# A change to a kernel

A Trainium2 kernel in Tile. Each change is traced through the code before it is run; then its result is given, and at the end why.

## The inputs

From the reference program:

~~~python
D_MODEL = 1024
BATCH = 1
SEQ = 1024
DEPTH = 2
HEAD_DIM = 64
ATTN_HEADS = 8
ATTN_KV_HEADS = 2
ATTN_GROUP = ATTN_HEADS // ATTN_KV_HEADS
WINDOW = 128
ATTN_BLOCK = 128
ROPE_THETA = 10000.0
RET_HEADS = 4
RET_DK = 64
RET_DV = 64
RET_CHUNK = 128
GLA_HEADS = 4
GLA_DK = 32
GLA_DV = 64
GLA_CHUNK = 64
GLA_GATE_RANK = 16
GLA_GATE_NORMALIZER = 16.0
EPS = 1e-6
ATTN_W = ATTN_HEADS * HEAD_DIM
RET_W = RET_HEADS * RET_DV
GLA_W = GLA_HEADS * GLA_DV
D_MIX = ATTN_W + RET_W + GLA_W
IN_SIZES = (
    ATTN_HEADS * HEAD_DIM, ATTN_KV_HEADS * HEAD_DIM, ATTN_KV_HEADS * HEAD_DIM, ATTN_W,
    RET_HEADS * RET_DK, RET_HEADS * RET_DK, RET_HEADS * RET_DV, RET_W,
    GLA_HEADS * GLA_DK, GLA_HEADS * GLA_DK, GLA_HEADS * GLA_DV, GLA_W,
    GLA_GATE_RANK,
)
D_IN = sum(IN_SIZES)
IN_SPLITS = [int(s) for s in np.cumsum(IN_SIZES)[:-1]]
kernel_name = "hymba_style_swa_retention_gla_hybrid"
_drawn_inputs = setup_inputs
def setup_inputs(seed: int = 0) -> dict:
    key = jax.random.key(seed)
    ks = jax.random.split(key, 16)
    f32 = jnp.float32
    x = jax.random.normal(ks[0], (BATCH, SEQ, D_MODEL), f32)
    c = jax.random.normal(ks[1], (BATCH, D_MODEL), f32)
    positions = jnp.broadcast_to(jnp.arange(SEQ, dtype=jnp.int32)[None, :], (BATCH, SEQ))
    w_mod = jax.random.normal(ks[2], (DEPTH, D_MODEL, 3 * D_MODEL), f32) * (0.5 * D_MODEL ** -0.5)
    b_mod = jax.random.normal(ks[3], (DEPTH, 3 * D_MODEL), f32) * 0.01
    pre_norm_gain = 1.0 + 0.02 * jax.random.normal(ks[4], (DEPTH, D_MODEL), f32)
    post_norm_gain = 1.0 + 0.02 * jax.random.normal(ks[5], (DEPTH, D_MODEL), f32)
    w_in = jax.random.normal(ks[6], (DEPTH, D_MODEL, D_IN), f32) * (D_MODEL ** -0.5)
    attn_sinks = 0.5 * jax.random.normal(ks[7], (DEPTH, ATTN_HEADS), f32)
    gla_gate_w = jax.random.normal(ks[8], (DEPTH, GLA_GATE_RANK, GLA_HEADS * GLA_DK), f32) * (GLA_GATE_RANK ** -0.5)
    gla_gate_b = 0.01 * jax.random.normal(ks[9], (DEPTH, GLA_HEADS * GLA_DK), f32)
    gla_norm_gain = 1.0 + 0.02 * jax.random.normal(ks[10], (DEPTH, GLA_DV), f32)
    w_out = jax.random.normal(ks[11], (DEPTH, D_MIX, D_MODEL), f32) * (D_MIX ** -0.5)
    return {"x": x, "c": c, "positions": positions, "w_mod": w_mod, "b_mod": b_mod,
            "pre_norm_gain": pre_norm_gain, "post_norm_gain": post_norm_gain, "w_in": w_in,
            "attn_sinks": attn_sinks, "gla_gate_w": gla_gate_w, "gla_gate_b": gla_gate_b,
            "gla_norm_gain": gla_norm_gain, "w_out": w_out}
def setup_inputs(seed=0):
    import zlib
    import numpy as np
    out = dict(_drawn_inputs(seed))
    spreads = {}
    factors = {'b_mod': 2.88,
     'pre_norm_gain': 3.588,
     'post_norm_gain': 6.445,
     'attn_sinks': 22.73,
     'gla_gate_b': 8.0,
     'gla_norm_gain': 8.0}
    for name, (base, spread) in spreads.items():
        noise = np.random.default_rng([zlib.crc32(name.encode()), seed]).standard_normal(out[name].shape)
        drawn = base * np.exp(spread * noise) if base else spread * noise
        out[name] = __import__('jax').numpy.asarray(drawn.astype(out[name].dtype))
    for name, factor in factors.items():
        out[name] = (out[name] * factor).astype(out[name].dtype)
    return out
~~~

## The kernel

This version passes the check below.

~~~python
import math
from contextlib import ExitStack
import numpy as np
import concourse.bass as bass
import concourse.tile as tile
from concourse import bass_utils, mybir
from concourse._compat import with_exitstack
F32 = mybir.dt.float32
F32R = mybir.dt.float32r
I32 = mybir.dt.int32
BF16 = mybir.dt.bfloat16
AF = mybir.ActivationFunctionType
ALU = mybir.AluOpType
AX = mybir.AxisListType
P = 128
D = 1024
S = 1024
DEPTH = 2
NT = S // P
NP_ = NT // 2
KT = D // P
EPS = 1e-6
AQ, AK, AV, AG = 0, 512, 640, 768
RQ, RK, RV, RG = 1280, 1536, 1792, 2048
GQ, GK, GV, GG, GA = 2304, 2432, 2560, 2816, 3072
D_IN = 3088
UNITS = [
    ("kv", AK), ("aq0", AQ), ("aq1", AQ + 256),
    ("gg", GG), ("rg", RG), ("gqk", GQ), ("gv", GV),
    ("rq", RQ), ("rk", RK), ("rv", RV),
    ("ag0", AG), ("ag1", AG + 256),
    ("o0", 0), ("o1", 256), ("o2", 512), ("o3", 768),
]
NU = len(UNITS)
UIDX = {n: i for i, (n, _) in enumerate(UNITS)}
LOG_CLAMP = -24.0
WIDE = ("kv", "gg", "gv", "rv", "o0")
def host_constants():
    f = np.float32
    c = {}
    c["ident"] = np.eye(P, dtype=f)
    i = np.arange(P)
    rope = np.power(f(10000.0), -np.arange(0, 64, 2, dtype=f) / f(64))
    ret = f(1.0) / np.power(f(10000.0), np.arange(32, dtype=f) / f(31))
    freq = np.concatenate([rope, ret]).astype(f)
    c["freq"] = np.broadcast_to(freq, (P, 64)).copy()
    c["causal"] = (i[:, None] <= i[None, :]).astype(f)
    c["mask2"] = ((i[:, None] <= i[None, :]) & (i[:, None] // 32 == i[None, :] // 32)).astype(f)
    c["curmask"] = (i[:, None] >= i[None, :]).astype(np.int32)
    sub = (i % 32) // 8
    c["slotmask"] = (sub[:, None] == np.arange(4)[None, :]).astype(f)
    gam = 1.0 - 2.0 ** (-5.0 - np.arange(4, dtype=np.float64))
    c["qdec"] = (gam[None, :] ** (i[:, None] + 1.0)).astype(f)
    c["kdec"] = (0.125 * gam[None, :] ** (-(i[:, None] + 1.0))).astype(f)
    cd = (gam ** 128.0)
    cdt = np.zeros((P, 2), f)
    for h in range(4):
        cdt[64 * (h % 2):64 * (h % 2) + 64, h // 2] = cd[h]
    c["cdt"] = cdt
    c["ones"] = np.ones((P, P), f)
    u = i[:, None]
    t = i[None, :]
    mats = []
    mats.append(((u >= 32 * (t // 32)) & (u <= t)).astype(f))
    for s in (1, 2, 3):
        mats.append(((u > t) & (u < 32 * s)).astype(f))
    def mid(pos, s, base):
        lo = base + 8 * s + 3
        return (u <= lo).astype(f) + 0.5 * (u == lo + 1)
    base = 32 * (t // 32)
    bcum = (u <= t).astype(f)
    mats.append((bcum - mid(t, sub[None, :], base)).astype(f))
    for s in range(4):
        m = mid(t, s, base) - bcum
        m = np.where((t % 32) < 8 * (s + 1), m, 0.0)
        mats.append(m.astype(f))
    mats.append(bcum.astype(f))
    mats.append((u > t).astype(f))
    c["tmats"] = np.stack(mats, 1)
    return c
CONSTS = host_constants()
NM = CONSTS["tmats"].shape[1]
CNAMES = list(CONSTS)
@with_exitstack
def trunk(ctx: ExitStack, tc: tile.TileContext, ins, cst, out):
    nc = tc.nc
    V, A, G, T = nc.vector, nc.scalar, nc.gpsimd, nc.tensor
    x_in, c_in, pos_in, w_mod, b_mod, pre_g, post_g, w_in, sinks, gw_in, gb_in, gn_in, w_out = [
        ins[n] for n in _INS
    ]
    cp = ctx.enter_context(tc.tile_pool(name="const", bufs=1))
    bp = ctx.enter_context(tc.tile_pool(name="big", bufs=NP_ + 2))
    gp = ctx.enter_context(tc.tile_pool(name="work", bufs=2))
    ps = ctx.enter_context(tc.tile_pool(name="psum", bufs=3, space=bass.MemoryType.PSUM))
    dr = ctx.enter_context(tc.tile_pool(name="dram", bufs=1, space=bass.MemoryType.DRAM))
    uid = [0]
    def nm(s):
        uid[0] += 1
        return f"{s}_{uid[0]}"
    def t2(dt=F32):
        return gp.tile([P, 512], dt, tag="t2", name=nm("t2"), bufs=B2)
    def t1(dt=F32):
        return gp.tile([P, 256], dt, tag="t1", name=nm("t1"), bufs=B1)
    def stage():
        return gp.tile([P, 512], F32, tag="st", name=nm("st"), bufs=BST)
    def small(w, dt=F32):
        return gp.tile([P, w], dt, tag="sm", name=nm("sm"), bufs=BS)
    def mm():
        return ps.tile([P, 512], F32, tag="mm", name=nm("mm"), bufs=MMB)
    def aux(dt=F32):
        return ps.tile([P, 512], dt, tag="aux", name=nm("aux"), bufs=8 - MMB)
    def f(ap):
        return ap.bitcast(F32)
    def h4(ap):
        return ap.rearrange("p (h q) -> p h q", h=4)
    clk = [0.0]
    jobs = []
    flags = {}
    def mult(dst, lhsT, rhs, start, stop):
        T.matmul(dst, lhsT, rhs, start=start, stop=stop)
        n = 1
        for d in rhs.shape[1:]:
            n *= d
        c = n / 2400.0
        if rhs.dtype == F32R:
            c = max(c, 0.107 if lhsT.shape[-1] > 64 else 0.055)
        else:
            c = max(4 * c, 0.21 if n > 2 else 0.03)
        clk[0] += c
    def transp(dst, src, idn):
        T.transpose(dst, src, idn)
        clk[0] += 0.056 if src.dtype == F32R else 0.109
    def job(gen):
        jobs.append([clk[0], None, gen])
    def flag(name, lat=0.0):
        flags[name] = clk[0] + lat
    def ready(j):
        need = j[1]
        if need is not None and need not in flags:
            return None
        return max(j[0], flags[need]) if need is not None else j[0]
    def step(j):
        try:
            y = next(j[2])
        except StopIteration:
            jobs.remove(j)
            return
        if isinstance(y, tuple):
            j[0], j[1] = clk[0] + y[0], y[1]
        else:
            j[0], j[1] = clk[0] + y, None
    def pump():
        moved = True
        while moved:
            moved = False
            for j in list(jobs):
                r = ready(j)
                if r is not None and r <= clk[0]:
                    step(j)
                    moved = True
                    break
    def await_flag(name):
        while name not in flags or flags[name] > clk[0]:
            pump()
            if name in flags and flags[name] <= clk[0]:
                break
            rs = [r for r in map(ready, jobs) if r is not None]
            if name in flags:
                rs.append(flags[name])
            assert rs, name
            clk[0] = max(clk[0], min(rs))
    def cload(name, dt=F32, eng=nc.sync):
        a = cst[name]
        t = cp.tile(list(a.shape), dt, name="c_" + name)
        eng.dma_start(t, a)
        return t
    c_nat = small(8)
    nc.sync.dma_start(c_nat, c_in.rearrange("o (p k) -> p (o k)", p=P))
    ident = cload("ident", eng=A)
    ones = cload("ones", eng=A)
    pos_i = gp.tile([8, P], I32, tag="row", name="posi", bufs=2)
    A.dma_start(pos_i, pos_in.rearrange("o (t p) -> (o t) p", p=P))
    freq = cload("freq", eng=A)
    c_act = cp.tile([P, 8], F32, name="c_act")
    th0 = small(8)
    A.activation(th0, c_nat, AF.Tanh, scale=0.5)
    V.scalar_tensor_tensor(c_act, th0, 1.0, c_nat, ALU.add, ALU.mult)
    V.tensor_scalar(c_act, c_act, 0.5, None, ALU.mult)
    identR = cp.tile([P, P], F32R, name="identR")
    V.tensor_copy(identR, ident)
    mhalf = cp.tile([P, 4], F32, name="mhalf")
    V.memset(mhalf, -0.5)
    xs = dr.tile([NT, P, D], F32, name="xs")
    mixS = dr.tile([NT, P, 2, KT, P], F32, name="mixS")
    aoS = dr.tile([NT, P, 4, P], F32, name="aoS")
    sgS = dr.tile([NT, P, 256], F32, name="sgS")
    srS = dr.tile([NT, P, 256], F32, name="srS")
    laS = dr.tile([NP_, P, 256], F32, name="laS")
    junk = cp.tile([P, 512], BF16, name="junk")
    modc = {}
    modg = {}
    def columns(pm, kk):
        tmp = t2()
        V.tensor_tensor(h4(tmp), h4(pm), ident.unsqueeze(1).to_broadcast((P, 4, P)), ALU.mult)
        col = small(4)
        V.tensor_reduce(col, h4(tmp), AX.X, ALU.add)
        return col
    def mod_rows(l, j, eng=nc.sync):
        rows = gp.tile([16, P], F32, tag="row", name=nm("rows"), bufs=2)
        eng.dma_start(rows[0:8, :], b_mod[l:l + 1, j * D:(j + 1) * D].rearrange("o (k p) -> (o k) p", p=P))
        eng.dma_start(rows[8:16, :], pre_g[l:l + 1, :].rearrange("o (k p) -> (o k) p", p=P))
        return rows
    def mod_rows_t(rows):
        pr = aux()
        transp(pr[:, 0:16], rows, ident[0:16, 0:16])
        rc = small(16)
        V.tensor_copy(rc, pr[:, 0:16])
        return rc
    def mod_cols(l, j, hh, pm, rc):
        res = modc[(l, j)]
        ks = slice(4 * hh, 4 * hh + 4)
        col = columns(pm, hh)
        if j == 0:
            V.tensor_tensor(res[:, ks], col, rc[:, ks], ALU.add)
        else:
            V.tensor_tensor(col, col, rc[:, ks], ALU.add)
            V.scalar_tensor_tensor(res[:, ks], col, 1.0, rc[:, 8 + 4 * hh:12 + 4 * hh], ALU.add, ALU.mult)
    def mod_tile(l, j):
        modc[(l, j)] = cp.tile([P, KT], F32, name=nm(f"mod{j}"), tag=f"mod{j}")
    def mod_first(rws, filler):
        wv = w_mod[0].rearrange("(p k) n -> p k n", k=KT)
        for j in range(2):
            mod_tile(0, j)
        rc = []
        shift, gain = modc[(0, 0)], modc[(0, 1)]
        def finish(hh, row, acc):
            pc = mm()
            for b in range(4):
                mult(pc[:, 4 + b:5 + b], acc[:, b * P:(b + 1) * P], ones[:, 0:1], True, True)
            for b in range(4):
                mult(pc[:, b:b + 1], row[0:1, b * P:(b + 1) * P], ones[0:1, 0:1], True, True)
            ks = slice(4 * hh, 4 * hh + 4)
            col = small(4)
            V.tensor_tensor(col, pc[:, 4:8], rc[1][:, ks], ALU.add)
            V.scalar_tensor_tensor(gain[:, ks], col, 1.0, rc[1][:, 8 + 4 * hh:12 + 4 * hh], ALU.add, ALU.mult)
            V.tensor_tensor(shift[:, ks], pc[:, 0:4], rc[0][:, ks], ALU.add)
            flag(("modh", 0, hh), 0.0)
        late = None
        for hh in range(2):
            wm = [bp.tile([P, KT, 512], F32, name=nm("wm"), tag="big") for _ in range(2)]
            acc = t2()
            pm = mm()
            for k in range(KT):
                if k % 2 == 0:
                    for j in range(2):
                        c0 = j * D + 512 * hh
                        nc.sync.dma_start(wm[j][:, k:k + 2, :], wv[:, k:k + 2, c0:c0 + 512])
                if k == 0:
                    V.tensor_scalar(acc, wm[1][:, k], c_act[:, k:k + 1], None, ALU.mult)
                else:
                    V.scalar_tensor_tensor(acc, wm[1][:, k], c_act[:, k:k + 1], acc, ALU.mult, ALU.add)
                mult(pm[0:1, :], c_act[:, k:k + 1], wm[0][:, k], k == 0, k == KT - 1)
                next(filler, None)
                if k == 3 and late:
                    rc.extend(mod_rows_t(r_) for r_ in rws)
                    finish(*late)
            row = gp.tile([1, 512], F32, tag="acc", name=nm("row"), bufs=1)
            A.activation(row, pm[0:1, :], AF.Copy)
            late = (hh, row, acc)
        finish(*late)
        pump()
    def mod_third(l, j):
        wv = w_mod[l].rearrange("(p k) n -> p k n", k=KT)
        if j < 2:
            mod_tile(l, j)
            rows = mod_rows(l, j)
            yield L["mod1"]
            rc = mod_rows_t(rows)
        else:
            res = cp.tile([P, D], F32, name=nm("modg"), tag="modg")
            modg[l] = res
        for hh in range(2):
            c0 = j * D + 512 * hh
            acc = gp.tile([P, 512], F32, tag="acc", name=nm("acc"), bufs=1)
            if j == 2:
                G.memset(acc, 0.0)
                nc.sync.dma_start(acc[0:1, :], b_mod[l:l + 1, c0:c0 + 512])
            for k in range(KT):
                wt = stage()
                nc.sync.dma_start(wt, wv[:, k, c0:c0 + 512])
                if k == 0 and j < 2:
                    V.tensor_scalar(acc, wt, c_act[:, k:k + 1], None, ALU.mult)
                else:
                    V.scalar_tensor_tensor(acc, wt, c_act[:, k:k + 1], acc, ALU.mult, ALU.add)
                yield L["mod2"]
            yield L["mod3"]
            pm = aux()
            mult(pm, ones, acc, True, True)
            if j < 2:
                mod_cols(l, j, hh, pm, rc)
                if j == 0:
                    flag(("modh", l, hh), L["mod4"])
            else:
                gain = stage()
                nc.sync.dma_start(gain, post_g[l:l + 1, 512 * hh:512 * hh + 512].to_broadcast((P, 512)))
                V.tensor_tensor(res[:, 512 * hh:512 * hh + 512], pm, gain, ALU.mult)
            yield L["mod5"]
        flag(("mod", l, j), L["mod6"])
    def mod_all(l, js, after=None):
        if after is not None:
            yield (0.0, after)
        for j in js:
            yield from mod_third(l, j)
    sincos = cp.tile([P, NT, 2, 64], F32, name="sincos")
    TWO_PI = 2.0 * math.pi
    def cw_consts(scale):
        rest = TWO_PI
        cs = []
        for _ in range(4):
            e = math.floor(math.log2(abs(rest))) if rest else 0
            q = 2.0 ** (e - 10)
            v = math.floor(rest / q) * q
            cs.append(v)
            rest -= v
        return [v * scale for v in cs]
    MAGIC = 1.5 * 2.0 ** 23
    posr = gp.tile([8, P], F32, tag="t1", name="posr", bufs=B1)
    V.tensor_copy(posr, pos_i)
    pposf = aux()
    transp(pposf[:, 0:8], posr, ident[0:8, 0:8])
    posf = small(8)
    V.tensor_copy(posf, pposf[:, 0:8])
    def tables():
        PIF = float(np.nextafter(np.float32(math.pi), np.float32(0)))
        ang = t2()
        V.tensor_tensor(ang.rearrange("p (t k) -> p t k", t=NT), posf.unsqueeze(2).to_broadcast((P, NT, 64)),
                        freq.unsqueeze(1).to_broadcast((P, NT, 64)), ALU.mult)
        yield
        nn = t2()
        V.tensor_scalar(nn, ang, 1.0 / (TWO_PI * 4096.0), MAGIC, ALU.mult, ALU.add)
        yield
        V.tensor_scalar(nn, nn, MAGIC, None, ALU.subtract)
        yield
        for cv in cw_consts(4096.0):
            V.scalar_tensor_tensor(ang, nn, -cv, ang, ALU.mult, ALU.add)
            yield
        for cc in range(2):
            n2 = t2()
            V.tensor_scalar(n2, ang, 1.0 / TWO_PI, 0.25 * cc, ALU.mult, ALU.add)
            yield
            V.tensor_scalar(n2, n2, MAGIC, None, ALU.add)
            yield
            V.tensor_scalar(n2, n2, MAGIC, None, ALU.subtract)
            yield
            red = t2()
            for i, cv in enumerate(cw_consts(1.0)):
                V.scalar_tensor_tensor(red, n2, -cv, red if i else ang, ALU.mult, ALU.add)
                yield
            if cc:
                V.tensor_scalar(red, red, math.pi / 2, None, ALU.add)
                yield
            V.tensor_scalar(red, red, PIF, -PIF, ALU.min, ALU.max)
            yield
            A.activation(sincos[:, :, cc, :], red.rearrange("p (t k) -> p t k", t=NT), AF.Sin)
            yield
    wtile = {}
    wnext = [0]
    def load_unit(gi):
        l, ui = divmod(gi, NU)
        name, c0 = UNITS[ui]
        src = w_out[l] if name[0] == "o" else w_in[l]
        wide = name in WIDE
        if wide:
            wt = bp.tile([P, 2, KT, 272], F32R, name=nm("ww"), tag="wide", bufs=1)
        else:
            wt = bp.tile([P, 2, KT, 256], F32R, name=nm("w"), tag="big")
        sv = src.rearrange("(k p) n -> p k n", p=P)
        for kc in range(KT // 2):
            st = stage().rearrange("p (k n) -> p k n", k=2)
            nc.sync.dma_start(st, sv[:, 2 * kc:2 * kc + 2, c0:c0 + 256])
            hi = wt[:, 0, 2 * kc:2 * kc + 2, 0:256]
            A.activation(hi, st, AF.Copy)
            E = G if kc in LO_POOL else V
            E.tensor_tensor(wt[:, 1, 2 * kc:2 * kc + 2, 0:256], st, f(hi), ALU.subtract)
        wtile[gi] = wt
        if name == "gg":
            gt = wt[:, :, :, 256:272]
            st = t1()
            sg = st[:, 0:128].rearrange("p (k n) -> p k n", k=KT)
            nc.sync.dma_start(sg, sv[:, :, GA:GA + 16])
            A.activation(gt[:, 0], sg, AF.Copy)
            V.tensor_tensor(gt[:, 1], sg, f(gt[:, 0]), ALU.subtract)
    def load_next(n=1):
        for _ in range(n):
            if wnext[0] < DEPTH * NU:
                load_unit(wnext[0])
                wnext[0] += 1
    def unit(l, name):
        return wtile[l * NU + UIDX[name]]
    PASSES = ((0, 0), (1, 0), (0, 1))
    def accum(dst, lhs_of, rhs_of):
        q = 0
        for a, b in PASSES:
            for k in range(KT):
                mult(dst, lhs_of(a, k), rhs_of(b, k), q == 0, q == 23)
                q += 1
                if q % CHUNK == 0:
                    pump()
    def project(dst, l, t, w, n=256):
        await_flag(("hT", l, t))
        c = slice((t % 2) * P, (t % 2) * P + P)
        h = hT[(l, t // 2)]
        accum(dst, lambda a, k: h[:, a, k, c], lambda b, k: w[:, b, k, 0:n])
    def rstd_of(ss, w, scale, eps):
        r = small(w)
        V.tensor_scalar(r, ss, scale, eps, ALU.mult, ALU.add)
        G.tensor_tensor(r, r, mhalf[:, :w], ALU.pow)
        return r
    def rstd2(ss):
        sst = small(1)
        V.tensor_tensor(sst, ss[:, 0:1], ss[:, 1:2], ALU.add)
        return rstd_of(sst, 1, 1.0 / D, EPS)
    hT = {}
    def pre(l, t, xt, early=False):
        p, tt = divmod(t, 2)
        if tt == 0:
            hT[(l, p)] = bp.tile([P, 2, KT, 256], F32R, name=nm("hT"), tag="big")
        h = hT[(l, p)]
        ss = small(2)
        for j in range(2):
            A.activation(junk, xt[j], AF.Square, accum_out=ss[:, j:j + 1])
        r = rstd2(ss)
        xn = [t2(), t2()] if l else xt
        for j in range(2):
            V.tensor_scalar(xn[j], xt[j], r, None, ALU.mult)
        yield L["pre1"]
        pts = {}
        def turn(j):
            pts[j] = aux()
            for k in range(4):
                transp(pts[j][:, k * P:(k + 1) * P], xn[j][:, k * P:(k + 1) * P], ident)
        if early:
            turn(0)
            turn(1)
        for j in range(2):
            yield (0.0, ("modh", l, j))
            if not early:
                turn(j)
            pt = pts[j]
            hf = t2()
            for k in range(4):
                kt = 4 * j + k
                ks = slice(k * P, (k + 1) * P)
                gain, shift = modc[(l, 1)][:, kt:kt + 1], modc[(l, 0)][:, kt:kt + 1]
                if k in TURN_ACT:
                    A.activation(hf[:, ks], pt[:, ks], AF.Identity, scale=gain, bias=shift)
                else:
                    V.tensor_scalar(hf[:, ks], pt[:, ks], gain, shift, ALU.mult, ALU.add)
            hv = hf.rearrange("p (k n) -> p k n", k=4)
            hi = h[:, 0, 4 * j:4 * j + 4, tt * P:(tt + 1) * P]
            A.activation(hi, hv, AF.Copy)
            V.tensor_tensor(h[:, 1, 4 * j:4 * j + 4, tt * P:(tt + 1) * P], hv, f(hi), ALU.subtract)
        flag(("hT", l, t), 3.0)
    def pre_first(t, early=False):
        xt = [t2(), t2()]
        for j in range(2):
            (A if early else nc.sync).dma_start(xt[j], x_in[0, t * P:(t + 1) * P, 512 * j:512 * j + 512])
        if not early:
            yield L["pf1"] + L["pf2"] * (t - 2)
        yield from pre(0, t, xt, early)
    rws = [mod_rows(0, 0, A), mod_rows(0, 1, A)]
    for t in range(2):
        job(pre_first(t, True))
    pump()
    tb = tables()
    for _ in range(7):
        next(tb)
    mod_first(rws, tb)
    for _ in tb:
        pass
    load_next()
    for t in range(2, NT):
        job(pre_first(t))
        if t == 3:
            pump()
            load_next(2)
    pump()
    causal = cload("causal")
    mask2 = cload("mask2")
    curmask = cload("curmask", I32)
    slotmask = cload("slotmask")
    qdec = cload("qdec")
    kdec = cload("kdec")
    cdt = cload("cdt")
    onesR = cp.tile([P, 2], F32R, name="onesR")
    V.tensor_copy(onesR, ones[:, 0:2])
    tmv = []
    kTr = []
    def load_tm():
        tmv.clear()
        kf = gp.tile([P, 1536], F32R, tag="k6", name=nm("k6"), bufs=1)
        for j in range(0, NM, 4):
            n = min(4, NM - j)
            st = stage()
            nc.sync.dma_start(st[:, 0:n * P], cst["tmats"][:, j:j + n, :].rearrange("p a b -> p (a b)"))
            V.tensor_copy(kf[:, j * P:(j + n) * P], st[:, 0:n * P])
            for q in range(j, j + n):
                tmv.append(kf[:, q * P:(q + 1) * P])
    def new_kT():
        kTr.clear()
        kf = gp.tile([P, 1536], F32R, tag="k6", name=nm("k6"), bufs=1)
        kTr.append(kf.rearrange("p (s v n) -> p s v n", s=3, v=4))
    gaT = [cp.tile([32, P], F32, name=f"gaT{i}") for i in range(2)]
    for g_ in gaT:
        V.memset(g_, 1.0)
    stR = cp.tile([P, 2, P], F32, name="stR")
    stG = cp.tile([P, 4, 64], F32, name="stG")
    sink8 = cp.tile([P, 2, 8], F32, name="sink8")
    nc.sync.dma_start(sink8.rearrange("p a b -> p (a b)"),
                      sinks.rearrange("(o a) b -> o (a b)", o=1).to_broadcast((P, 16)))
    V.tensor_scalar(sink8, sink8, 8.0, None, ALU.mult)
    gwt = cp.tile([32, 2, P], F32, name="gwt")
    V.memset(gwt, 0.0)
    for l in range(DEPTH):
        nc.sync.dma_start(gwt[0:16, l, :], gw_in[l])
        nc.sync.dma_start(gwt[16:17, l, :], gb_in[l:l + 1, :])
    gn5 = cp.tile([P, 2, 64], F32, name="gn5")
    nc.sync.dma_start(gn5.rearrange("p a b -> p (a b)"),
                      gn_in.rearrange("(o a) b -> o (a b)", o=1).to_broadcast((P, 128)))
    V.tensor_scalar(gn5, gn5, 0.5, None, ALU.mult)
    def rotary(dst, src, nh, t, kind):
        s4 = src.rearrange("p (h c k) -> p h c k", h=nh, c=2)
        sn = sincos[:, t, 0, kind * 32:kind * 32 + 32]
        cs = sincos[:, t, 1, kind * 32:kind * 32 + 32]
        a = t1()
        b = t1()
        a4 = a[:, 0:nh * 64].rearrange("p (h c k) -> p h c k", h=nh, c=2)
        b4 = b[:, 0:nh * 64].rearrange("p (h c k) -> p h c k", h=nh, c=2)
        V.tensor_tensor(a4, s4, cs.unsqueeze(1).unsqueeze(1).to_broadcast((P, nh, 2, 32)), ALU.mult)
        snb = sn.unsqueeze(1).to_broadcast((P, nh, 32))
        V.tensor_tensor(b4[:, :, 0, :], s4[:, :, 1, :], snb, ALU.mult)
        V.tensor_tensor(b4[:, :, 1, :], s4[:, :, 0, :], snb, ALU.mult)
        d4 = dst.rearrange("p (h c k) -> p h c k", h=nh, c=2)
        G.tensor_tensor(d4[:, :, 0, :], a4[:, :, 0, :], b4[:, :, 0, :], ALU.subtract)
        G.tensor_tensor(d4[:, :, 1, :], a4[:, :, 1, :], b4[:, :, 1, :], ALU.add)
    vtiles = {}
    def attn_kv(l, t, pk):
        kr = t1()
        rotary(kr[:, 0:128], pk[:, 0:128], 2, t, 0)
        ks = t2(F32R)[:, 0:384].rearrange("p (v c d) -> p v c d", v=2, c=3)
        krv = kr[:, 0:128].rearrange("p (v d) -> p v d", v=2)
        A.activation(ks[:, :, 0:3:2, :], krv.unsqueeze(2).to_broadcast((P, 2, 2, 64)), AF.Copy)
        V.tensor_tensor(ks[:, :, 1, :], krv, f(ks[:, :, 0, :]), ALU.subtract)
        vt = t1(F32R).rearrange("p (v a d) -> p v a d", v=2, a=2)
        pv = pk[:, 128:256].rearrange("p (v d) -> p v d", v=2)
        A.activation(vt[:, :, 0], pv, AF.Copy)
        V.tensor_tensor(vt[:, :, 1], pv, f(vt[:, :, 0]), ALU.subtract)
        vtiles[t] = vt
        yield L["kv1"]
        if t >= 3:
            for g in range(2):
                yield (0.0, ("S", l, t - 2, g))
        pt = aux(F32R)
        for v in range(2):
            for ab in range(2):
                transp(pt[:, (2 * v + ab) * P:(2 * v + ab + 1) * P],
                       ks[:, v, ab:ab + 2, :].rearrange("p a d -> p (a d)"), identR)
        V.tensor_copy(kTr[0][:, t % 3], f(pt).rearrange("p (v n) -> p v n", v=4))
        flag(("kT", l, t), L["kv2"])
    def attn_q(l, t, g, pq):
        qr = t1()
        rotary(qr, pq[:, 0:256], 4, t, 0)
        qs_ = t2(F32R)
        qs = qs_.rearrange("p (h c d) -> p h c d", h=4, c=2)
        qrv = qr.rearrange("p (h d) -> p h d", h=4)
        A.activation(qs[:, :, 0, :], qrv, AF.Copy)
        V.tensor_tensor(qs[:, :, 1, :], qrv, f(qs[:, :, 0, :]), ALU.subtract)
        yield L["aq1"]
        pt = aux(F32R)
        for h in range(4):
            transp(pt[:, h * P:(h + 1) * P], qs_[:, h * P:(h + 1) * P], identR)
        qT = t2(F32R)
        A.activation(qT, f(pt), AF.Copy)
        yield (L["aq2"], ("kT", l, t))
        sm = gp.tile([P, 4, 129], F32, tag="smx", name=nm("smx"), bufs=SMB)
        V.tensor_copy(sm[:, :, 128], sink8[:, l, 4 * g:4 * g + 4])
        if t == 0:
            G.memset(sm[:, :, 0:128], -1e30)
        for h2 in range(2):
            pss = aux()
            for hh in range(2):
                h = 2 * h2 + hh
                for ab in range(2):
                    if t == 0:
                        dst = pss[:, hh * 256:hh * 256 + 128]
                        rhs = kTr[0][:, 0, 2 * g + ab, :]
                        cur = 0
                    else:
                        s0, s1 = (t - 1) % 3, t % 3
                        lo, hi = min(s0, s1), max(s0, s1)
                        cur = 0 if s1 == lo else 1
                        dst = pss[:, hh * 256:(hh + 1) * 256]
                        rhs = kTr[0][:, lo:hi + 1:hi - lo, 2 * g + ab, :]
                    mult(dst, qT[:, h * P:(h + 1) * P], rhs, ab == 0, ab == 1)
            pv = pss.rearrange("p (h c n) -> p h c n", h=2, c=2)
            sv = sm[:, 2 * h2:2 * h2 + 2, 0:128]
            if t > 0:
                A.activation(sv, pv[:, :, 1 - cur, :], AF.Copy)
            V.copy_predicated(sv, curmask.unsqueeze(1).to_broadcast((P, 2, P)), pv[:, :, cur, :])
        mx = small(4)
        V.tensor_reduce(mx, sm, AX.X, ALU.max)
        V.tensor_scalar(mx, mx, -0.125, None, ALU.mult)
        sums = small(4)
        for h in range(4):
            A.activation(sm[:, h, :], sm[:, h, :], AF.Exp, scale=0.125, bias=mx[:, h:h + 1],
                         accum_out=sums[:, h:h + 1])
        rs = small(4)
        V.reciprocal(rs, sums)
        G.tensor_tensor(sm[:, :, 0:128], sm[:, :, 0:128], rs.unsqueeze(2).to_broadcast((P, 4, P)), ALU.mult)
        flag(("S", l, t, g))
        yield L["aq3"]
        pp = aux()
        for h in range(4):
            transp(pp[:, h * P:(h + 1) * P], sm[:, h, 0:128], ident)
        pf = [t2(F32R), t2(F32R)]
        A.activation(pf[0], pp, AF.Copy)
        V.tensor_tensor(pf[1], pp, f(pf[0]), ALU.subtract)
        parts = []
        if t > 0:
            pr = [t2(F32R), t2(F32R)]
            for a in range(2):
                G.affine_select(h4(pr[a]), h4(f(pf[a])), [[0, 4], [-1, P]], ALU.is_ge, 0.0, base=-1,
                                channel_multiplier=1)
            parts.append((vtiles[t - 1], pr))
        for a in range(2):
            G.affine_select(h4(pf[a]), h4(f(pf[a])), [[0, 4], [1, P]], ALU.is_ge, 0.0, base=0, channel_multiplier=-1)
        parts.append((vtiles[t], pf))
        yield L["aq4"]
        po = aux()
        n = 2 * len(parts)
        q = 0
        for vt, pvv in parts:
            for pa in range(2):
                mult(po, vt[:, g].rearrange("p a d -> p (a d)"), pvv[pa], q == 0, q == n - 1)
                q += 1
        ao = t1()
        pov = po.rearrange("p (k c q) -> p k c q", k=2, c=2)
        aov = ao.rearrange("p (k q) -> p k q", k=2)
        for c in range(2):
            A.activation(aov[64 * c:64 * c + 64], pov[64:128, :, c, :], AF.Copy)
            V.tensor_tensor(aov[64 * c:64 * c + 64], aov[64 * c:64 * c + 64], pov[0:64, :, c, :], ALU.add)
        nc.sync.dma_start(aoS[t, :, 2 * g:2 * g + 2, :], aov)
        flag(("ao", l, t, g), L["aq5"])
    def store_mix(t, kt0, src, n):
        mh = t1(F32R)
        ml = t1(F32R)
        mhv = mh[:, 0:n * P].rearrange("p (k q) -> p k q", k=n)
        mlv = ml[:, 0:n * P].rearrange("p (k q) -> p k q", k=n)
        A.activation(mhv, src, AF.Copy)
        V.tensor_tensor(mlv, src, f(mhv), ALU.subtract)
        nc.sync.dma_start(mixS[t, :, 0, kt0:kt0 + n, :], f(mhv))
        nc.sync.dma_start(mixS[t, :, 1, kt0:kt0 + n, :], f(mlv))
    def head_norm_gate(l, t, po, gate, scale, eps, kt0):
        sq = t1()
        A.activation(sq, po, AF.Square)
        ss = small(4)
        V.tensor_reduce(ss, h4(sq), AX.X, ALU.add)
        r = rstd_of(ss, 4, scale, eps)
        g1 = t1()
        V.tensor_tensor(h4(g1), h4(po), r.unsqueeze(2).to_broadcast((P, 4, 64)), ALU.mult)
        G.tensor_tensor(g1, g1, gate, ALU.mult)
        yield L["hn1"]
        pt = aux()
        for j in range(2):
            transp(pt[:, j * P:(j + 1) * P], g1[:, j * P:(j + 1) * P], ident)
        store_mix(t, kt0, pt[:, 0:256].rearrange("p (k q) -> p k q", k=2), 2)
        flag(("mix", l, t, kt0), L["hn2"])
    def silu2(pg):
        th = t1()
        A.activation(th, pg, AF.Tanh, scale=0.5)
        sg = t1()
        V.scalar_tensor_tensor(sg, th, 1.0, pg, ALU.add, ALU.mult)
        return sg
    def gla_logits(l, t, pg, pa, zz):
        sg = silu2(pg)
        so = t1()
        G.tensor_tensor(h4(so), h4(sg), gn5[:, l].unsqueeze(1).to_broadcast((P, 4, 64)), ALU.mult)
        nc.sync.dma_start(sgS[t], so)
        ga = small(16)
        A.activation(ga, pa, AF.Copy)
        yield L["gz1"]
        pt = aux()
        transp(pt[0:16, 0:P], ga, ident)
        A.activation(gaT[t % 2][0:16, :], pt[0:16, 0:P], AF.Copy)
        yield L["gz2"]
        pz = aux()
        mult(pz[:, 0:P], gaT[t % 2], gwt[:, l, :], True, True)
        A.activation(zz[t // 4][:, (t % 4) * P:(t % 4 + 1) * P], pz[:, 0:P], AF.Copy)
        flag(("z", l, t))
    def gla_log(l, zz):
        for t in range(NT):
            yield (0.0, ("z", l, t))
        ee = [t2(), t2()]
        for e, z in zip(ee, zz):
            A.activation(e, z, AF.Abs)
            A.activation(e, e, AF.Exp, scale=-1.0)
        for e in ee:
            A.activation(e, e, AF.Ln, bias=1.0)
        for e, z in zip(ee, zz):
            V.tensor_scalar(z, z, 0.0, None, ALU.min)
            V.tensor_tensor(z, z, e, ALU.subtract)
            V.tensor_scalar(z, z, 1.0 / 16.0, None, ALU.mult)
        for p in range(NP_):
            nc.sync.dma_start(laS[p], zz[p // 2][:, 256 * (p % 2):256 * (p % 2) + 256])
        flag(("la", l), L["gl1"])
    dec = {}
    def gla_decays(l, p):
        yield (0.0, ("la", l))
        if p > 0:
            yield (0.0, ("dec0", l, p - 1))
        la = t1()
        nc.sync.dma_start(la, laS[p])
        hl = t2(F32R)
        hc = t2(F32R)
        lc = t1()
        A.activation(hl[:, 0:256], la, AF.Copy)
        V.tensor_tensor(hl[:, 256:512], la, f(hl[:, 0:256]), ALU.subtract)
        V.tensor_scalar(lc, la, LOG_CLAMP, None, ALU.max)
        A.activation(hc[:, 0:256], lc, AF.Copy)
        V.tensor_tensor(hc[:, 256:512], lc, f(hc[:, 0:256]), ALU.subtract)
        yield L["gd1"]
        es = []
        for m0 in range(0, NM, 2):
            n = min(2, NM - m0)
            pe = aux()
            for j in range(n):
                m = m0 + j
                src = hc if 4 <= m <= 8 else hl
                for a in range(2):
                    mult(pe[:, j * 256:(j + 1) * 256], tmv[m], src[:, 256 * a:256 * a + 256], a == 0, a == 1)
            et = t2()
            A.activation(et[:, 0:n * 256], pe[:, 0:n * 256], AF.Exp)
            for j in range(n):
                es.append(et[:, j * 256:(j + 1) * 256])
            yield L["gd2"]
        eb = small(2)
        for tt in range(2):
            pb = aux()
            for a in range(2):
                mult(pb[:, 0:2], hl[:, 256 * a + P * tt:256 * a + P * tt + P], onesR, a == 0, a == 1)
            A.activation(eb[:, tt:tt + 1], pb[:, 0:1], AF.Exp)
        dec[(l, p)] = (es, eb)
        flag(("dec", l, p), L["gd3"])
    QSC = 32.0 ** -0.5
    def gla_core(l, t, qk, v):
        p, tt = divmod(t, 2)
        yield (L["gc1"], ("dec", l, p))
        es, eb = dec[(l, p)]
        if tt == 1:
            flag(("dec0", l, p))
        q, k = qk[:, 0:128], qk[:, 128:256]
        kv4 = h4(k)
        ex = [e[:, P * tt:P * tt + P] for e in es]
        s1q_, s1k_ = t2(), t2()
        G.memset(s1q_, 0.0)
        G.memset(s1k_, 0.0)
        s1q, s1k = h4(s1q_), h4(s1k_)
        qe = t1()
        V.tensor_tensor(qe[:, 0:128], q, ex[0], ALU.mult)
        V.tensor_tensor(qe[:, 128:256], q, ex[4], ALU.mult)
        qk2 = [t2(), t2()]
        q2, k2 = [a.rearrange("p (h s d) -> p h s d", h=4, s=4) for a in qk2]
        for s in range(4):
            V.tensor_scalar(q2[:, :, s, :], h4(qe[:, 128:256]), slotmask[:, s:s + 1], None, ALU.mult)
            V.tensor_tensor(k2[:, :, s, :], kv4, h4(ex[5 + s]), ALU.mult)
        for a in range(1, 4):
            V.transpose(s1q[32 * a:32 * a + 32, :, 32 * a:32 * a + 32], h4(qe[32 * a:32 * a + 32, 0:128]))
        ke = t2()
        for s in range(1, 4):
            V.tensor_tensor(ke[0:32 * s, (s - 1) * P:s * P], k[0:32 * s], ex[s][0:32 * s], ALU.mult)
            for a in range(s):
                V.transpose(s1k[32 * s:32 * s + 32, :, 32 * a:32 * a + 32],
                            h4(ke[32 * a:32 * a + 32, (s - 1) * P:s * P]))
        qb = t1()
        G.tensor_tensor(qb[:, 0:128], q, ex[9], ALU.mult)
        G.tensor_tensor(qb[:, 128:256], k, ex[10], ALU.mult)
        yield L["gc2"]
        T2 = [t2(), t2()]
        for j in range(2):
            pt = aux()
            for h in range(4):
                transp(pt[:, h * P:(h + 1) * P], qk2[j][:, h * P:(h + 1) * P], ident)
            A.activation(T2[j], pt, AF.Copy)
        if t > 0:
            pt = aux()
            transp(pt[:, 0:P], qb[:, 0:128], ident)
            A.activation(ke[:, 384:512], pt[:, 0:P], AF.Copy)
        yield L["gc3"]
        s1 = aux()
        s2 = aux()
        for h in range(4):
            mult(s2[:, h * P:(h + 1) * P], T2[1][:, h * P:(h + 1) * P], T2[0][:, h * P:(h + 1) * P], True, True)
        for h in range(4):
            mult(s1[:, h * P:(h + 1) * P], s1k[:, h, :], s1q[:, h, :], True, True)
        sc = t2()
        V.tensor_tensor(h4(sc), h4(s2), mask2.unsqueeze(1).to_broadcast((P, 4, P)), ALU.mult)
        V.tensor_tensor(sc, sc, s1, ALU.add)
        yield L["gc4"]
        if t > 0:
            yield (0.0, ("stG", l, t))
        po = aux()
        if t > 0:
            mult(po[:, 0:256], ke[:, 384:512], stG.rearrange("p h d -> p (h d)"), True, False)
        for h in range(4):
            mult(po[:, 64 * h:64 * h + 64], sc[:, h * P:(h + 1) * P], v[:, 64 * h:64 * h + 64],
                 t == 0, t == 0 or h == 3)
        if t < NT - 1:
            pst = aux()
            mult(pst[:, 0:256], qb[:, 128:256], v, True, True)
            for h in range(4):
                r = slice(32 * h, 32 * h + 32)
                V.scalar_tensor_tensor(stG[r, h, :], stG[r, h, :], eb[r, tt:tt + 1], pst[r, 64 * h:64 * h + 64],
                                       ALU.mult, ALU.add)
            flag(("stG", l, t + 1), L["gc5"])
        gate = t1()
        nc.sync.dma_start(gate, sgS[t])
        yield from head_norm_gate(l, t, po[:, 0:256], gate, 1.0 / 64.0, EPS, 6)
    def ret_rot(t, src, dec_):
        r = t1()
        rotary(r, src, 4, t, 1)
        V.tensor_tensor(h4(r), h4(r), dec_.unsqueeze(2).to_broadcast((P, 4, 64)), ALU.mult)
        return r
    def ret_core(l, t, q, k, v):
        yield L["rc1"]
        pt = aux()
        for j in range(2):
            transp(pt[:, j * P:(j + 1) * P], q[:, j * P:(j + 1) * P], ident)
            transp(pt[:, (2 + j) * P:(3 + j) * P], k[:, j * P:(j + 1) * P], ident)
        tt_ = t2()
        qT = tt_[:, 0:256]
        kTt = tt_[:, 256:512]
        A.activation(tt_, pt, AF.Copy)
        yield L["rc2"]
        sp = [aux(), aux()]
        for h in range(4):
            r = slice(64 * (h % 2), 64 * (h % 2) + 64)
            c = slice((h // 2) * P, (h // 2) * P + P)
            mult(sp[h % 2][:, c], kTt[r, c], qT[r, c], True, True)
        sc = t2()
        scv = h4(sc)
        for c in range(2):
            V.tensor_tensor(scv[:, c:4:2], sp[c][:, 0:256].rearrange("p (h q) -> p h q", h=2),
                            causal.unsqueeze(1).to_broadcast((P, 2, P)), ALU.mult)
        yield L["rc3"]
        if t > 0:
            yield (0.0, ("stR", l, t))
        po = aux()
        for j in range(2):
            if t > 0:
                mult(po[:, j * P:(j + 1) * P], qT[:, j * P:(j + 1) * P], stR[:, j, :], True, False)
            for h in (2 * j, 2 * j + 1):
                mult(po[:, 64 * h:64 * h + 64], sc[:, h * P:(h + 1) * P], v[:, 64 * h:64 * h + 64],
                     t == 0, t == 0 or h % 2 == 1)
        if t < NT - 1:
            pst = aux()
            for j in range(2):
                mult(pst[:, j * P:(j + 1) * P], k[:, j * P:(j + 1) * P], v[:, j * P:(j + 1) * P], True, True)
            for c in range(2):
                r = slice(64 * c, 64 * c + 64)
                blk = stR[r, :, 64 * c:64 * c + 64]
                V.tensor_tensor(blk, blk, pst[r, 0:256].rearrange("p (j n) -> p j n", j=2)[:, :, 64 * c:64 * c + 64],
                                ALU.add)
            V.tensor_tensor(stR, stR, cdt.unsqueeze(2).to_broadcast((P, 2, P)), ALU.mult)
            flag(("stR", l, t + 1), L["rc4"])
        sg = t1()
        nc.sync.dma_start(sg, srS[t])
        yield from head_norm_gate(l, t, po[:, 0:256], sg, 4.0 / 64.0, 4.0 * EPS, 4)
    def y_half(l, t, nh, mixt, ss, yg):
        pm = mm()
        for u in range(2):
            w = unit(l, f"o{2 * nh + u}")
            accum(pm[:, u * 256:(u + 1) * 256],
                  lambda a, k: mixt[a][k // 4][:, (k % 4) * P:(k % 4 + 1) * P], lambda b, k: w[:, b, k, 0:256])
        A.activation(junk, pm, AF.Square, accum_out=ss[:, nh:nh + 1])
        V.tensor_tensor(yg, pm, modg[l][:, 512 * nh:512 * nh + 512], ALU.mult)
    def load_mix(l, t):
        for kt0 in (0, 2, 4, 6):
            await_flag(("mix", l, t, kt0))
        mixt = [[t2(F32R), t2(F32R)], [t2(F32R), t2(F32R)]]
        for a in range(2):
            for j in range(2):
                nc.sync.dma_start(f(mixt[a][j]), mixS[t, :, a, 4 * j:4 * j + 4].rearrange("p k q -> p (k q)"))
        return mixt
    def finish(l, t, ss, yg):
        r = rstd2(ss)
        xt = [t2(), t2()]
        for j in range(2):
            sl = slice(512 * j, 512 * j + 512)
            nc.sync.dma_start(xt[j], x_in[0, t * P:(t + 1) * P, sl] if l == 0 else xs[t, :, sl])
            V.scalar_tensor_tensor(xt[j], yg[j], r, xt[j], ALU.mult, ALU.add)
            nc.sync.dma_start(out[0, t * P:(t + 1) * P, sl] if l == DEPTH - 1 else xs[t, :, sl], xt[j])
        yield L["fin1"]
        if l + 1 < DEPTH:
            yield from pre(l + 1, t, xt)
    def layer(l):
        job(mod_all(l, (2,)))
        new_kT()
        for p in range(NP_):
            last = p == NP_ - 1
            for name in ("kv", "aq0", "aq1"):
                w = unit(l, name)
                for tt in range(2):
                    t = 2 * p + tt
                    pk = mm()
                    project(pk[:, 0:256], l, t, w)
                    job(attn_kv(l, t, pk) if name == "kv" else attn_q(l, t, int(name[2]), pk))
                    pump()
                if last:
                    load_next()
        if l + 1 < DEPTH:
            job(mod_all(l + 1, (1, 0), ("mod", l, 2)))
        w = unit(l, "gg")
        zz = [t2(), t2()]
        for t in range(NT):
            pg = mm()
            project(pg[:, 0:272], l, t, w, 272)
            job(gla_logits(l, t, pg[:, 0:256], pg[:, 256:272], zz))
            pump()
        load_next()
        job(gla_log(l, zz))
        for t in range(NT):
            await_flag(("z", l, t))
        await_flag(("S", l, NT - 1, 1))
        load_tm()
        for p in range(NP_):
            job(gla_decays(l, p))
        w = unit(l, "rg")
        for t in range(NT):
            pg = mm()
            project(pg[:, 0:256], l, t, w)
            nc.sync.dma_start(srS[t], silu2(pg[:, 0:256]))
        load_next()
        G.memset(stG, 0.0)
        for p in range(NP_):
            last = p == NP_ - 1
            qks = []
            for name in ("gqk", "gv"):
                w = unit(l, name)
                for tt in range(2):
                    t = 2 * p + tt
                    pm = mm()
                    project(pm[:, 0:256], l, t, w)
                    if name == "gqk":
                        qk = t1()
                        A.activation(qk[:, 0:128], pm[:, 0:128], AF.Copy, scale=QSC)
                        A.activation(qk[:, 128:256], pm[:, 128:256], AF.Copy)
                        qks.append(qk)
                    else:
                        v = t1()
                        A.activation(v, pm[:, 0:256], AF.Copy)
                        job(gla_core(l, t, qks[tt], v))
                    pump()
                if last:
                    load_next()
        G.memset(stR, 0.0)
        for p in range(NP_):
            last = p == NP_ - 1
            rr = {}
            for name in ("rq", "rk", "rv"):
                w = unit(l, name)
                for tt in range(2):
                    t = 2 * p + tt
                    pm = mm()
                    project(pm[:, 0:256], l, t, w)
                    src = pm[:, 0:256]
                    if name == "rv":
                        v = t1()
                        A.activation(v, src, AF.Copy)
                        job(ret_core(l, t, rr[("rq", tt)], rr[("rk", tt)], v))
                    else:
                        rr[(name, tt)] = ret_rot(t, src, qdec if name == "rq" else kdec)
                    pump()
                if last:
                    load_next()
        for p in range(NP_):
            h = hT[(l, p)]
            for name in ("ag0", "ag1"):
                w = unit(l, name)
                g = int(name[2])
                pm = mm()
                for kk in range(2):
                    accum(pm[:, kk * 256:(kk + 1) * 256], lambda a, k: w[:, a, k, kk * P:(kk + 1) * P],
                          lambda b, k: h[:, b, k, :])
                for tt in range(2):
                    t = 2 * p + tt
                    await_flag(("ao", l, t, g))
                    src = pm.rearrange("p (k c q) -> p k c q", k=2, c=2)[:, :, tt, :]
                    th = t1()
                    thv = th.rearrange("p (k q) -> p k q", k=2)
                    ao = t1()
                    aov = ao.rearrange("p (k q) -> p k q", k=2)
                    nc.sync.dma_start(aov, aoS[t, :, 2 * g:2 * g + 2, :])
                    A.activation(thv, src, AF.Tanh, scale=0.5)
                    V.scalar_tensor_tensor(thv, thv, 1.0, src, ALU.add, ALU.mult)
                    V.scalar_tensor_tensor(aov, thv, 0.5, aov, ALU.mult, ALU.mult)
                    store_mix(t, 2 * g, aov, 2)
                    flag(("mix", l, t, 2 * g), L["lay1"])
                pump()
            if p < NP_ - 1:
                load_next()
        await_flag(("mod", l, 2))
        mx = {0: load_mix(l, 0)}
        for t in range(NT - 2):
            mx[t + 1] = load_mix(l, t + 1)
            ss = small(2)
            yg = [t2(), t2()]
            for nh in range(2):
                y_half(l, t, nh, mx[t], ss, yg[nh])
            job(finish(l, t, ss, yg))
            pump()
        hold = {}
        for t in range(NT - 2, NT):
            if t + 1 < NT:
                mx[t + 1] = load_mix(l, t + 1)
            hold[t] = (mx[t], small(2), [t2(), t2()])
            y_half(l, t, 0, hold[t][0], hold[t][1], hold[t][2][0])
        load_next()
        for t in range(NT - 2, NT):
            y_half(l, t, 1, hold[t][0], hold[t][1], hold[t][2][1])
            job(finish(l, t, hold[t][1], hold[t][2]))
            pump()
        if l + 1 < DEPTH:
            await_flag(("hT", l + 1, 6))
        load_next(2)
    for l in range(DEPTH):
        layer(l)
    while jobs:
        clk[0] = max(clk[0], min(r for r in map(ready, jobs) if r is not None))
        pump()
B2, B1, BS, BST, MMB, SMB = 20, 8, 16, 4, 4, 2
LO_POOL = (1, 3)
TURN_ACT = (1, 3)
L = {"pf1": 6.0, "pf2": 1.0, "mod1": 10.0, "mod2": 6.0, "mod3": 14.0, "mod4": 1.0, "mod5": 2.0, "mod6": 1.0, "pre1": 5.5, "kv1": 3.5, "kv2": 1.0, "aq1": 3.5, "aq2": 1.2, "aq3": 7.0, "aq4": 4.5, "aq5": 4.0, "hn1": 6.0, "hn2": 4.0, "gz1": 1.0, "gz2": 1.0, "gl1": 10.0, "gd1": 5.5, "gd2": 0.3, "gd3": 1.5, "gc1": 0.5, "gc2": 4.0, "gc3": 2.5, "gc4": 2.0, "gc5": 1.5, "rc1": 3.5, "rc2": 1.2, "rc3": 1.5, "rc4": 1.5, "fin1": 4.0, "lay1": 6.0}
CHUNK = 6
_INS = ["x", "c", "positions", "w_mod", "b_mod", "pre_norm_gain", "post_norm_gain", "w_in", "attn_sinks",
        "gla_gate_w", "gla_gate_b", "gla_norm_gain", "w_out"]
def kernel(**inputs):
    import concourse.bacc as _bacc
    nc = _bacc.Bacc("TRN2", target_bir_lowering=False, num_devices=1)
    arrays, ins, cst = {}, {}, {}
    for name in _INS:
        a = np.ascontiguousarray(inputs[name])
        arrays[f"in_{name}_dram"] = a
        ins[name] = nc.dram_tensor(f"in_{name}_dram", a.shape, mybir.dt.from_np(a.dtype), kind="ExternalInput").ap()
    for name in CNAMES:
        a = np.ascontiguousarray(CONSTS[name])
        arrays[f"cst_{name}_dram"] = a
        cst[name] = nc.dram_tensor(f"cst_{name}_dram", a.shape, mybir.dt.from_np(a.dtype), kind="ExternalInput").ap()
    out = nc.dram_tensor("out_0_dram", (1, S, D), F32, kind="ExternalOutput").ap()
    with tile.TileContext(nc) as tc:
        with tc.manual_schedule(engines={mybir.EngineType.PE}):
            trunk(tc, ins, cst, out)
    r = bass_utils.run_bass_kernel_spmd(nc, [arrays], core_ids=[0])
    return r.results[0]["out_0_dram"]
~~~

## The check

Each version is built for the chip and then run in the instruction-level simulator with its race detector on. The run must end, and the outputs must be finite and agree with the reference within bounds. A version can fail by a data race, a semaphore race, a deadlock, NaN or inf, wrong values, a read of memory that it has not written, or a refusal by the build. The simulator fills memory that was never written with NaN and refuses most reads of bytes that still belong to an earlier tile. Tile gives a tile its slot at its first write; tiles of one tag take their slots in the order in which the code first writes them, while other ready work may be reordered; a deadlock over slots is found when the kernel is built.

## Change 1, to the kernel above

~~~diff
--- before.py
+++ after.py
@@ -236,9 +236,9 @@
         def finish(hh, row, acc):
             pc = mm()
             for b in range(4):
+                mult(pc[:, b:b + 1], row[0:1, b * P:(b + 1) * P], ones[0:1, 0:1], True, True)
+            for b in range(4):
                 mult(pc[:, 4 + b:5 + b], acc[:, b * P:(b + 1) * P], ones[:, 0:1], True, True)
-            for b in range(4):
-                mult(pc[:, b:b + 1], row[0:1, b * P:(b + 1) * P], ones[0:1, 0:1], True, True)
             ks = slice(4 * hh, 4 * hh + 4)
             col = small(4)
             V.tensor_tensor(col, pc[:, 4:8], rc[1][:, ks], ALU.add)
@@ -260,8 +260,11 @@
                 else:
                     V.scalar_tensor_tensor(acc, wm[1][:, k], c_act[:, k:k + 1], acc, ALU.mult, ALU.add)
                 mult(pm[0:1, :], c_act[:, k:k + 1], wm[0][:, k], k == 0, k == KT - 1)
-                next(filler, None)
+                if not hh:
+                    next(filler, None)
+                    next(filler, None)
                 if k == 3 and late:
+                    pump()
                     rc.extend(mod_rows_t(r_) for r_ in rws)
                     finish(*late)
             row = gp.tile([1, 512], F32, tag="acc", name=nm("row"), bufs=1)
@@ -473,7 +476,7 @@
         job(pre_first(t, True))
     pump()
     tb = tables()
-    for _ in range(7):
+    for _ in range(9):
         next(tb)
     mod_first(rws, tb)
     for _ in tb:
~~~

### Trace

1. The diff, hunk by hunk.
- Hunk 1: in `finish`, the four `row` matmuls into `pc[:, 0:4]` now precede the four `acc` matmuls into `pc[:, 4:8]`. One PSUM tile of tag `mm`.
- Hunk 2: in `mod_first`, the filler advances twice per k when `hh` is 0 and not at all when it is 1. A `pump()` is added before `mod_rows_t` at `k == 3` of the second half. The pump may touch tags `aux`, `t2` and the jobs list.
- Hunk 3: nine `next(tb)` calls before `mod_first` instead of seven. Tag `t2`.

2. Hunk 1: does a later `start=True` in the same bank damage an earlier column? The Trainium skill's PSUM page states that `first_mm` clears written-bits over the bank and leaves data. Each column is one complete matmul with nothing added afterwards, so columns 0:4 keep their values. Operands are unchanged. This closes.

3. Hunks 2 and 3, the filler. `tables` yields 1+1+1+4 = 7 times, then 3+4+1+1 = 9 for `cc` 0, then 10 for `cc` 1, so 26 in all. Nine calls in front plus 16 in the first half make 25, and `for _ in tb` takes the rest. The bare `next(tb)` never meets exhaustion. Tables create `ang`, `nn`, two `n2` and two `red`; the order against `acc` changes, but with four `xt` and two `acc` that is 12 tiles against `B2` = 20. No slot of `t2` is short here.

4. The added `pump()`: which jobs are pending, and are they due? Before it, `pposf` was transposed from an F32 source, so `clk[0]` = 0.109. Two jobs `pre_first(0, True)` and `pre_first(1, True)` were then added. The earlier `pump()` ran each through the loads, the squares and the scaling to `yield L["pre1"]`, so both are due at 0.109 + 5.5 = 5.609.

5. The clock at the new pump. Each `mult(pm[0:1, :], ...)` has n = 512 in F32, so it adds 4 × 512/2400 = 0.853. Eight in the first half give about 6.94. In the second half k = 0..3 adds four more, about 10.35. In the first half `late` is None, so no pump happens there. At `hh` = 1, `k` = 3 both jobs are due.

6. What each job does in that pump. `early` is true, so `turn(0)` and `turn(1)` run: each does `pts[j] = aux()` and four transposes into it. Then comes `yield (0.0, ("modh", l, j))` with j = 0. That flag is set only inside `finish`, and `finish(*late)` stands two lines below the pump. `ready` therefore returns None, and the job stops without any code reading its `pts`. The second job does the same. Four `aux` tiles are now written and none of their readers is issued.

7. How many `aux` slots exist? `bufs=8 - MMB` with `MMB` = 4 gives 4. The earlier tile `pposf` has its reader `V.tensor_copy(posf, ...)` and frees its slot. The four `pts` tiles then fill all four.

8. The next line is `rc.extend(mod_rows_t(r_) for r_ in rws)`. It calls `pr = aux()` and writes it by `transp(pr[:, 0:16], rows, ...)`. This is a fifth `aux` tile. Can a slot free itself first? The only readers of `pts` are the `A.activation(hf[:, ks], pt[:, ks], ...)` and `V.tensor_scalar(hf[:, ks], pt[:, ks], gain, shift, ...)` lines. Their `gain` and `shift` come from `modc`, whose columns `finish` writes from `rc[1]` and `rc[0]`. Those `rc` tiles are copies of `pr`.

9. So `pr` needs a slot from a `pts` tile, the release needs its readers, the readers need `modc`, and `modc` needs `pr`. Reordering cannot help: tiles of one tag get their first writes in code order, and the PE is also under `manual_schedule`, so `pr` cannot precede the `pts` transposes. The cycle runs through data, not only through order.

10. Was the same reached before? Without the pump, the jobs resume only at the final `pump()` of `mod_first`, after both `finish` calls. Both flags are then set, so each job runs from `turn` to its reads without stopping and frees its tiles. The difference is exactly the added line.

11. Weighing: the matmul swap and the filler pace close. The `aux` cycle depends on no timing, since the Python-side clock is fixed arithmetic with a wide margin (10.35 against 5.609). The forecast is a slot deadlock, expected when the kernel is built, before any value exists.

Verdict before the run: it deadlocks (chance of passing: 3 in 100).

### Result

The version deadlocked.

~~~text
DeadlockException: Deadlock detected!
Tile aux_39_238 (needed by I-239, InstMatmult from kernel.py::131) is waiting for a slot of tag 'aux' of pool 'psum' (bufs=4); all of that tag's slots are held by aux_35_218, aux_36_223, aux_37_228, aux_38_233.
Tile st_67_358 (needed by I-359, InstDMACopy from kernel.py::383) is waiting for a slot of tag 'st' of pool 'work' (bufs=4); all of that tag's slots are held by st_62_341, st_63_345, st_64_349, st_65_353.
Tile smx_188_983 (needed by I-985, InstMemset from kernel.py::591) is waiting for a slot of tag 'smx' of pool 'work' (bufs=2); all of that tag's slots are held by smx_152_797, smx_171_911.
Tile rows_610_3051 (needed by I-3052, InstDMACopy from kernel.py::210) is waiting for a slot of tag 'row' of pool 'work' (bufs=2); all of that tag's slots are held by rows_5_104, rows_6_107.
If the tiles on a line above must be live at the same time, raise bufs= for their tag or give some of them another tag.
  line 1063, in kernel: with tile.TileContext(nc) as tc:
~~~

## Why change 1 failed

Another version passed the same check. Against the failing version:

~~~diff
--- before.py
+++ after.py
@@ -210,8 +210,8 @@
         eng.dma_start(rows[0:8, :], b_mod[l:l + 1, j * D:(j + 1) * D].rearrange("o (k p) -> (o k) p", p=P))
         eng.dma_start(rows[8:16, :], pre_g[l:l + 1, :].rearrange("o (k p) -> (o k) p", p=P))
         return rows
-    def mod_rows_t(rows):
-        pr = aux()
+    def mod_rows_t(rows, pool=aux):
+        pr = pool()
         transp(pr[:, 0:16], rows, ident[0:16, 0:16])
         rc = small(16)
         V.tensor_copy(rc, pr[:, 0:16])
@@ -265,7 +265,7 @@
                     next(filler, None)
                 if k == 3 and late:
                     pump()
-                    rc.extend(mod_rows_t(r_) for r_ in rws)
+                    rc.extend(mod_rows_t(r_, mm) for r_ in rws)
                     finish(*late)
             row = gp.tile([1, 512], F32, tag="acc", name=nm("row"), bufs=1)
             A.activation(row, pm[0:1, :], AF.Copy)
~~~

The message has `aux_39_238`, needed by I-239, waiting while `aux_35_218`, `aux_36_223`, `aux_37_228` and `aux_38_233` hold all four slots (`bufs=8 - MMB`, `MMB` = 4).

The added `pump()` causes this. Both `pre_first` jobs are due at 5.609. At `hh` = 1, `k` = 3 the clock is 0.109 + 12 × 0.853, about 10.35. Each job is `early`, so it runs `turn(0)` and `turn(1)`, takes two `aux` tiles and stops at `yield (0.0, ("modh", l, j))`. For layer 0, `finish` sets that flag, and it comes after the pump. The next `aux` tile is `pr` in `mod_rows_t`, likely the tile of I-239.

The cycle is one of data. The four tiles are released by readers that use `modc`. `finish` computes `modc` from `rc`, and `rc` is copied from `pr`. The rule is first writes of a tag in code order, given by the check, and the slot count comes from the code. The held `rows_5_104` and `rows_6_107` fit `rws` stuck in front of those transposes. The `st` and `smx` lines are likely consequences.

In the repair, `pool=aux` with `pr = pool()` and the call `mod_rows_t(r_, mm)` give `pr` a slot in tag `mm`. There `pm` of the first half is freed by the copy into `row`, so the other `pm`, two `pr` and `pc` fit in four. That cures the cycle, with the pump kept.

On a chip. The build stops while the instructions are being ordered, so no program exists and nothing reaches a chip.

The trace in hindsight. The forecast was right. Steps 6 to 9 decided it: two parked jobs hold four `aux` tiles, `pr` is the fifth, and their readers need `modc`, which needs `pr`. The message prints exactly this holding of four and the waiting fifth.

The numbers recount: 26 yields in `tables`, 9 + 16 = 25 before the last loop, 5.609 for the jobs, about 6.94 and 10.35 for the clock, 12 `t2` tiles against 20. 

The result bears out step 9, which said that reordering could not free a slot. The trace named no second fault, and the repaired version, which keeps the rest of change 1, passed.

To carry over. When a job pump is moved ahead of the code that sets a flag, count the tiles each job writes before it parks on that flag, and check whether producing the flag's data needs a further tile of the same tag.
